# A change to a kernel

A Trainium2 kernel in raw Bass. Each change is traced through the code before it is run; then its result is given, and at the end why.

## The inputs

From the reference program:

~~~python
D_MODEL = 1024
BATCH = 1
SEQ = 512
DEPTH = 2
DEC_BATCH = 8
DEC_SEQ = 1
PAST_LEN = 4096
PAGE_SIZE = 128
N_EVEN = (DEPTH + 1) // 2
N_ODD = DEPTH // 2
D_POOL = D_MODEL // 2
POOL_WINDOWS = (2, 4, 8, 16)
N_POOL_GROUPS = len(POOL_WINDOWS)
POOL_GROUP_DIM = D_POOL // N_POOL_GROUPS
POOL_HIST = max(POOL_WINDOWS) - 1
D_CONV = D_MODEL // 2
CONV_WIDTH = 3
CONV_HIST = CONV_WIDTH - 1
D_IN_EVEN = D_POOL + 3 * D_CONV
D_SGU = D_MODEL
CHUNK = 128
N_SGU_HEADS = 8
SGU_HEAD_DIM = D_SGU // N_SGU_HEADS
N_GROUPS = 4
EXPERTS_PER_GROUP = 4
N_EXPERTS = N_GROUPS * EXPERTS_PER_GROUP
TOP_K = 2
D_EXPERT = 512
EPS = 1e-6
kernel_name = "hybrid_pool_conv_sgu_hmoe_step"
_drawn_inputs = setup_inputs
def setup_inputs(seed: int = 0) -> dict:
    key = jax.random.key(seed)
    ks = jax.random.split(key, 24)
    f32 = jnp.float32
    def nrm(k, shape, scale):
        return jax.random.normal(k, shape, f32) * scale
    return {
        "x_prompt": nrm(ks[0], (BATCH, SEQ, D_MODEL), 1.0),
        "x_sample": nrm(ks[1], (DEC_BATCH, DEC_SEQ, D_MODEL), 1.0),
        "state_pool": nrm(ks[2], (N_EVEN, DEC_BATCH, POOL_HIST, D_POOL), 1.0),
        "state_conv": nrm(ks[3], (N_EVEN, DEC_BATCH, CONV_HIST, D_CONV), 1.0),
        "norm_mix": 1.0 + nrm(ks[4], (DEPTH, D_MODEL), 0.05),
        "w_in_even": nrm(ks[5], (N_EVEN, D_MODEL, D_IN_EVEN), D_MODEL ** -0.5),
        "w_pool": nrm(ks[6], (N_EVEN, N_POOL_GROUPS, POOL_GROUP_DIM, POOL_GROUP_DIM), POOL_GROUP_DIM ** -0.5),
        "pool_scale": 1.0 + nrm(ks[7], (N_EVEN, D_POOL), 0.1),
        "conv_w": nrm(ks[8], (N_EVEN, CONV_WIDTH, D_CONV), CONV_WIDTH ** -0.5),
        "w_out_even": nrm(ks[9], (N_EVEN, D_POOL + D_CONV, D_MODEL), (D_POOL + D_CONV) ** -0.5),
        "w_in_odd": nrm(ks[10], (N_ODD, D_MODEL, 2 * D_SGU), D_MODEL ** -0.5),
        "sgu_norm": 1.0 + nrm(ks[11], (N_ODD, D_SGU), 0.05),
        "w_sgu": nrm(ks[12], (N_ODD, N_SGU_HEADS, CHUNK, CHUNK), CHUNK ** -0.5),
        "b_sgu": 1.0 + nrm(ks[13], (N_ODD, N_SGU_HEADS, CHUNK), 0.1),
        "w_out_odd": nrm(ks[14], (N_ODD, D_SGU, D_MODEL), D_SGU ** -0.5),
        "norm_ffn": 1.0 + nrm(ks[15], (DEPTH, D_MODEL), 0.05),
        "w_router_group": nrm(ks[16], (DEPTH, D_MODEL, N_GROUPS), D_MODEL ** -0.5),
        "b_router_group": nrm(ks[17], (DEPTH, N_GROUPS), 0.01),
        "w_router_expert": nrm(ks[18], (DEPTH, D_MODEL, N_EXPERTS), D_MODEL ** -0.5),
        "b_router_expert": nrm(ks[19], (DEPTH, N_EXPERTS), 0.01),
        "w_gate": nrm(ks[20], (DEPTH, N_EXPERTS, D_MODEL, D_EXPERT), D_MODEL ** -0.5),
        "w_up": nrm(ks[21], (DEPTH, N_EXPERTS, D_MODEL, D_EXPERT), D_MODEL ** -0.5),
        "w_down": nrm(ks[22], (DEPTH, N_EXPERTS, D_EXPERT, D_MODEL), D_EXPERT ** -0.5),
        "norm_final": 1.0 + nrm(ks[23], (D_MODEL,), 0.05),
    }
def setup_inputs(seed=0):
    import zlib
    import numpy as np
    out = dict(_drawn_inputs(seed))
    spreads = {}
    factors = {'b_router_group': 6.733, 'b_router_expert': 4.366}
    for name, (base, spread) in spreads.items():
        noise = np.random.default_rng([zlib.crc32(name.encode()), seed]).standard_normal(out[name].shape)
        drawn = base * np.exp(spread * noise) if base else spread * noise
        out[name] = __import__('jax').numpy.asarray(drawn.astype(out[name].dtype))
    for name, factor in factors.items():
        out[name] = (out[name] * factor).astype(out[name].dtype)
    return out
~~~

## The kernel

This version passes the check below. Parts that the changes do not touch are left out, as marked.

~~~python
from contextlib import ExitStack
import concourse.bass as bass
from concourse import mybir
F32 = mybir.dt.float32
BF16 = mybir.dt.bfloat16
I32 = mybir.dt.int32
U32 = mybir.dt.uint32
ALU = mybir.AluOpType
ACT = mybir.ActivationFunctionType
AX_X = mybir.AxisListType.X
P = 128
D = 1024
SEQ = 512
NS = 8
T = SEQ + NS
PARTS = [(0, 2 * P), (2 * P, T)]
NT = 5
ROWS = [P, P, P, P, NS]
KC = D // P
NG, EPG = 4, 4
NE = NG * EPG
DE = 512
FC = DE // P
PH, CH = 15, 2
# ... lines 25 to 31 stand in the diff
BIG = -3.0e38
def need(eng, sem, count):
    if isinstance(count, int) and count <= 0:
        return
    eng.wait_ge(sem, count)
class Chain:
    def __init__(self, eng, sem):
        self.eng, self.sem, self.n = eng, sem, 0
    def __call__(self, ins):
        self.n += 1
        ins.then_inc(self.sem, 1)
        self.eng.wait_ge(self.sem, self.n)
def trunk(nc, x_prompt, x_sample, state_pool, state_conv, norm_mix, w_in_even, w_pool, pool_scale,
# ... lines 45 to 47 left out
    with ExitStack() as ctx:
        def sb(name, shape, dt=F32):
            return ctx.enter_context(nc.sbuf_tensor(name, shape, dt))
        def sem(name):
# ... lines 52 to 58 stand in the diff
        arena_a = sb("arena_a", [P, 16 * T])
        arena_b = sb("arena_b", [P, KC * T])
        arena_c = sb("arena_c", [P, NT * D])
        ident = sb("ident", [P, P])
# ... lines 63 to 66 left out
        pairs_b = sb("pairs_b", [P, NT, NE], BF16)
# ... lines 68 to 72 left out
        wr = sb("wr", [P, 2, KC, NG + NE])
        br = sb("br", [P, 2, NG + NE])
        per_layer = sb("per_layer", [P, 4 * P + 4 * NS * (PH + CH)])
        wpool_sb = per_layer[:, 0:512].rearrange("p (g d) -> p g d", g=4)
# ... lines 77 to 83 stand in the diff
        rs = sb("rs", [P, 5, NT])
        lg = sb("lg", [P, NT, NG + NE])
        lg2 = sb("lg2", [P, NT * 5, 4])
# ... lines 87 to 89 left out
        best = sb("best", [P, 3, NT * 5])
        ex = sb("ex", [P, NT, 2 * NG])
        ex2 = sb("ex2", [P, NT, NG])
# ... lines 93 to 106 stand in the diff
        jidx = sb("jidx", [P, MAX_OVER])
        thr = sb("thr", [P, 4])
        thr2 = sb("thr2", [P, 4])
        valid = sb("valid", [P, NT])
        table_f = sb("table_f", [P, 2 * TABLE + 1])
        table = sb("table", [P, 2 * TABLE + 1], I32)
# ... lines 113 to 123 left out
        xg = [arena_a[:, k * D:(k + 1) * D] for k in range(2)]
        xgT = arena_a[:, 2048:3072].rearrange("p (c s) -> p c s", c=KC)
        act_g = arena_a[:, 3072:3584]
        hid = arena_a[:, 3584:4096]
        hidT = arena_a[:, 4096:4608].rearrange("p (c s) -> p c s", c=FC)
        yg = [arena_a[:, k * D:(k + 1) * D] for k in range(8)]
        hT = arena_b[:, :].rearrange("p (c t) -> p c t", c=KC)
# ... lines 131 to 133 left out
        xs = arena_c[:, :].rearrange("p (j d) -> p j d", j=NT)
# ... lines 135 to 139 left out
        zeros = arena_c[:, 4608:5120]
        ps = ctx.enter_context(nc.psum_tensor("ps", [P, 8, 512], F32))
        def bank2(b):
            return ps[:, b:b + 2, :].rearrange("p b n -> p (b n)")
        ld_x = [sem(f"ld_x{j}") for j in range(NT)]
        ld_vec, ld_hist, ld_ws, ld_small = sem("ld_vec"), sem("ld_hist"), sem("ld_ws"), sem("ld_small")
        ld_g = [sem("ld_gsgu"), sem("ld_bsgu"), sem("ld_gfin")]
        ld_in = [[sem(f"ld_in{l}{q}") for q in range(4)] for l in range(2)]
        ld_out = [[sem(f"ld_out{l}{h}") for h in range(2)] for l in range(2)]
        ld_w = [[[sem(f"ld_w{l}{k}{p}") for p in range(2)] for k in range(3)] for l in range(2)]
        const_step, consts = sem("const_step"), sem("consts")
        dve_step = sem("dve_step")
        tails = sem("tails")
        vec_t, vec_e = sem("vec_t"), sem("vec_e")
        sq_done, rt_done, rc_done, xs_done = sem("sq_done"), sem("rt_done"), sem("rc_done"), sem("xs_done")
        tr_done, ev_d, ev_a = sem("tr_done"), sem("ev_d"), sem("ev_a")
        mm_done, mm_free = sem("mm_done"), sem("mm_free")
        z_done, conv_done, dif_done, yb_done = sem("z_done"), sem("conv_done"), sem("dif_done"), sem("yb_done")
        pool_mm, ya_done = sem("pool_mm"), sem("ya_done")
        ost_t, ost_e = sem("ost_t"), sem("ost_e")
        wo_done, x_upd = sem("wo_done"), sem("x_upd")
        vt_done, v_cp, v_sq, v_rt, vn_done = sem("vt_done"), sem("v_cp"), sem("v_sq"), sem("v_rt"), sem("vn_done")
        mix_mm, mix_done = sem("mix_mm"), sem("mix_done")
# ... lines 163 to 175 stand in the diff
        y_add, results_in = sem("y_add"), sem("results_in")
        fin_done, fin_st = sem("fin_done"), sem("fin_st")
        QUARTERS = [[2, 3, 0, 1], [2, 3, 0, 1]]
# ... lines 179 to 188 left out
        experts = [[expert_view(w, l) for w in (w_gate, w_up, w_down)] for l in range(2)]
        def load_pairs(eng):
            return NE // 2 + eng.value_load(table[0:1, 2 * TABLE:2 * TABLE + 1], min_val=0,
                                            max_val=MAX_OVER // 2)
        def run_blocks(eng, l, body):
            eng.wait_ge(slots_ok, l + 1)
# ... lines 195 to 205 left out
        def small_loads(sp):
            sp.dma_start(raw_hist, state_pool[0].rearrange("b t c -> (b t) c")).then_inc(ld_hist, 16)
            sp.dma_start(raw_chist, state_conv[0].rearrange("b t c -> (b t) c")).then_inc(ld_hist, 16)
            sp.dma_start(raw_ws, w_sgu[0].rearrange("h t s -> t h s")).then_inc(ld_ws, 16)
            sp.dma_start(wpool_sb[:, :, :], w_pool[0].rearrange("g c d -> c g d")).then_inc(ld_small, 16)
            for l in range(2):
                sp.dma_start(wr[:, l, :, 0:NG], w_rg[l].rearrange("(c p) e -> p c e", p=P)).then_inc(ld_small, 16)
                sp.dma_start(wr[:, l, :, NG:], w_re[l].rearrange("(c p) e -> p c e", p=P)).then_inc(ld_small, 16)
            sp.dma_start(br[:, :, 0:NG], b_rg.partition_broadcast(P)).then_inc(ld_small, 16)
            sp.dma_start(br[:, :, NG:], b_re.partition_broadcast(P)).then_inc(ld_small, 16)
# ... lines 216 to 218 left out
        def _(sp):
            xp = x_prompt[0].rearrange("(j p) d -> j p d", p=P)
            for j in range(NT):
                src = xp[j] if j < 4 else x_sample.rearrange("b s d -> (b s) d")
                sp.dma_start(x[0:ROWS[j], j, :], src).then_inc(ld_x[j], 16)
            def projections(l, w_in, w_out):
                for n in range(4):
                    if l == 1:
# ... lines 227 to 232 stand in the diff
                        small_loads(sp)
                for h in range(2):
                    if l == 1:
                        sp.wait_ge(moe[0]["y_mm"], 2 * pairs - 1 + h)
                    sp.dma_start(as_kn(half_buf[h], KC),
                                 w_out[0].rearrange("(c p) n -> p c n", p=P)[:, :, h * 512:(h + 1) * 512]
                                 ).then_inc(ld_out[l][h], 16)
            def load_weights(l, k, par, src):
                sp.dma_start(as_kn(wbuf[k][par], KC if k < 2 else FC), src).then_inc(ld_w[l][k][par], 16)
# ... lines 242 to 253 stand in the diff
                    for par in range(2):
                        b = 2 * i + par
                        e = sp.value_load(table[0:1, bass.ds(b, 1)], min_val=0, max_val=NE - 1)
                        for k, used in enumerate(("h1_mm", "h3_mm", "y_mm")):
                            sp.wait_ge(m[used], b - 1)
                            load_weights(l, k, par, experts[l][k][bass.ds(e, 1)].rearrange(
                                "a p c n -> (a p) c n"))
                return pairs
            projections(0, w_in_even, w_out_even)
# ... lines 263 to 268 stand in the diff
            step(pool.memset(ident[:, :], 0.0))
            step(pool.affine_select(out=ident[:, :], in_=ident[:, :], compare_op=ALU.not_equal, fill=1.0,
                                    base=0, pattern=[[-1, P]], channel_multiplier=1))
            step(pool.memset(ones[:, :], 1.0))
            pool.affine_select(out=before_b[:, :], in_=ones[:, :], compare_op=ALU.is_gt, fill=0.0,
                               base=0, pattern=[[1, P]], channel_multiplier=-1)
            pool.memset(ones_b[:, :], 1.0)
            pool.memset(zero16[:, :], 0.0)
            pool.affine_select(out=upto[:, :], in_=ones[:, :], compare_op=ALU.is_ge, fill=0.0,
                               base=0, pattern=[[1, P]], channel_multiplier=-1)
            flt = dict(allow_small_or_imprecise_dtypes=True)
            pool.memset(eps[:, :], EPS)
            pool.memset(ss[:, :, :], 1.0)
            pool.memset(lg[:, :, :], 0.0)
            pool.iota(pri[:, :], [[-1, 4]], base=4, channel_multiplier=0, **flt)
# ... lines 284 to 289 stand in the diff
            step(pool.affine_select(out=valid[:, NT - 1:NT], in_=ones[:, 0:1], compare_op=ALU.is_gt,
                                    fill=0.0, base=NS, pattern=[[0, 1]], channel_multiplier=-1))
# ... lines 292 to 301 stand in the diff
                m = moe[l]
                if l == 1:
                    pool.dma_start(g_sgu, sgu_norm[0].partition_broadcast(P)).then_inc(ld_g[0], 16)
                    pool.wait_ge(mm_done, 64)
# ... lines 306 to 331 stand in the diff
                    pool.wait_ge(m["y_a"], b)
                    pool.dma_start(yrows[bass.ds((b - 1) * P, P), :], yo[1 - par]
                                   ).then_inc(m["st_y"][1 - par], 16)
# ... lines 335 to 341 left out
                pool.wait_ge(m["ld_x"][0], 16 * pairs + 16)
                pool.sem_inc(results_in, 1)
                pool.wait_ge(results_in, l + 1)
                for j in range(NT):
                    for k in range(2):
                        q = 2 * j + k
                        if q >= 8:
# ... lines 349 to 355 stand in the diff
            def transpose_tile(ph, j, src, first_bank):
                for c in range(KC):
                    last = pe.transpose(ps[:, first_bank + c // 4, (c % 4) * P:(c % 4) * P + ROWS[j]],
                                        src[0:ROWS[j], c * P:(c + 1) * P], ident[0:ROWS[j], 0:ROWS[j]])
                return last
            def normed_tile(ph, j):
                n = NT * ph + j
# ... lines 363 to 368 stand in the diff
                for q in range(4):
                    w = as_kn(quarter_buf[q], KC)
                    pe.wait_ge(ld_in[l][q], 16)
                    for part, (t0, t1) in enumerate(PARTS):
# ... lines 373 to 375 left out
                        for mcol in range(4):
# ... lines 377 to 380 left out
                            last.then_inc(mm_done, 1)
                            n += 1
                            extra(n - 32 * l)
            def project_out(l, ready):
                for h in range(2):
                    pe.wait_ge(ld_out[l][h], 16)
                for j in range(NT):
# ... lines 388 to 395 left out
                    last.then_inc(wo_done, 1)
# ... lines 397 to 421 left out
            def experts_blocks(l):
                m = moe[l]
                def rows_T(b, par):
                    pe.wait_ge(m["ld_x"][par], 16 * (before_x + 1))
# ... lines 426 to 428 left out
                    last.then_inc(m["xT_mm"], 1)
                def up(kind, bank, b, par, i, done):
                    pe.wait_ge(ld_w[l][kind][par], 16 * (before_same(b, par, i) + 1))
# ... lines 432 to 436 left out
                def hidden_T(b):
# ... lines 438 to 441 left out
                    last.then_inc(m["hT_mm"], 1)
                def down(b, par, n):
                    pe.wait_ge(ld_w[l][2][par], 16 * n)
                    need(pe, m["hT_e"], b + 1)
                    need(pe, m["y_d"], b)
                    need(pe, m["y_a"], b)
                    w = as_kn(wbuf[2][par], FC)
                    for k in range(FC):
                        for h in range(2):
# ... lines 451 to 456 stand in the diff
                    nonlocal before_x
                    first = isinstance(b, int) and b == 0
                    pe.wait_ge(m["xT_d"], b + 1)
                    pe.wait_ge(m["xT_a"], b + 1)
                    need(pe, m["silu"], b)
# ... lines 462 to 467 stand in the diff
                        before_x = (b + 1) // 2 if isinstance(b, int) else i
                        rows_T(b + 1, 1 - par)
                    if not first:
                        down(b - 1, 1 - par, (b + 1) // 2 if isinstance(b, int) else i)
# ... lines 472 to 483 left out
            pe.wait_ge(vec_e, 2)
# ... lines 485 to 543 left out
            for j in range(NT):
                pe.wait_ge(vn_done, j + 1)
                need(pe, mix_done, j - 1)
                for h in range(NH):
                    rhs = wsT[:, h, :] if j < 4 else wdiag[:, h, :]
                    last = pe.matmul(ps[:, 4 + 2 * (j % 2) + h // 4, (h % 4) * P:(h % 4) * P + ROWS[j]],
                                     xs[0:ROWS[j], j, h * P:(h + 1) * P], rhs, start=True, stop=True,
                                     skip_group_check=True)
# ... lines 552 to 560 left out
        def _(act):
# ... lines 562 to 573 left out
            def evacuate(ph, j, dst):
                n = NT * ph + j
                row = (0, 2, 1, 3)[ph]
                act.wait_ge(tr_done, n + 1)
                for c in range(4, KC):
                    last = act.activation(dst[:, c, tok(j)],
                                          ps[:, 5 + 2 * (j % 2), (c - 4) * P:(c - 4) * P + ROWS[j]],
                                          ACT.Copy, scale=vecT[:, c, row:row + 1])
                last.then_inc(ev_a, 1)
# ... lines 583 to 601 left out
            def experts_blocks(l):
                m = moe[l]
                row = 2 + l
                def rows_T(b):
# ... lines 606 to 609 left out
                    last.then_inc(m["xT_a"], 1)
                def result(b, par, stored):
                    act.wait_ge(m["y_mm"], b + 1)
                    need(act, m["st_y"][par], 16 * stored)
                    act.copy(yo[par][:, 512:1024], ps[:, 3, :]).then_inc(m["y_a"], 1)
                rows_T_first = True
                def body(b, par, i, last):
# ... lines 617 to 620 left out
                    act.wait_ge(m["h1_mm"], b + 1)
                    need(act, m["hid"], b)
                    act.activation(act_g, ps[:, 0, :], ACT.Silu).then_inc(m["silu"], 1)
                    if not last:
                        act.wait_ge(m["h3_mm"], b + 1)
# ... lines 626 to 629 left out
                result(2 * pairs - 1, 1, pairs - 1)
            for j in range(NT):
                act.wait_ge(ld_x[j], 16)
# ... lines 633 to 641 stand in the diff
                    act.wait_ge(ost_t, 1)
                    act.copy(ost_z, ps[0:CH + NS, 4, :]).then_inc(ost_e, 1)
                    act.wait_ge(ost_t, 2)
                    act.copy(ost_u, ps[0:PH + NS, 5, :]).then_inc(ost_e, 1)
                    act.wait_ge(ost_e, 2)
                    act.dma_start(conv_p[0, 0], ost_z[0:CH, :]).then_inc(out_st, 16)
                    act.dma_start(conv_s[0, :, CH - 1, :], ost_z[CH:CH + NS, :]).then_inc(out_st, 16)
                    act.dma_start(pool_p[0, 0], ost_u[0:PH, :]).then_inc(out_st, 16)
                    act.dma_start(pool_s[0, :, PH - 1, :], ost_u[PH:PH + NS, :]).then_inc(out_st, 16)
# ... lines 651 to 656 left out
                else:
# ... lines 658 to 661 left out
                    act.dma_start(v_p[0, 0], xs[:, 3, :]).then_inc(out_st, 16)
                    act.dma_start(v_s[0].rearrange("b s d -> (b s) d"), xs[0:NS, 4, :]).then_inc(out_st, 16)
                ph = 2 * l + 1
# ... lines 665 to 669 left out
                evacuate(ph, NT - 1, rT)
                exponentials(l)
                experts_blocks(l)
                if l == 0:
# ... lines 674 to 681 stand in the diff
                act.activation(junk[r, :], x[r, j, :], ACT.Square, accum_out=ss[r, 4, j:j + 1]).then_inc(v_sq, 1)
# ... lines 683 to 696 stand in the diff
            def scale_rows(ph, j):
                n = NT * ph + j
                r = slice(0, ROWS[j])
                dve.wait_ge(rt_done, n + 1)
                dve.reciprocal(rs[r, ph, j:j + 1], rt[r, ph, j:j + 1]).then_inc(rc_done, 1)
                dve.wait_ge(rc_done, n + 1)
                dve.tensor_scalar(xs[r, j, :], x[r, j, :], rs[r, ph, j:j + 1], None, ALU.mult
                                  ).then_inc(xs_done, 1)
            def gain(row, n):
                return vecT[:, 0:4, row:row + 1].to_broadcast([P, 4, n])
            def evacuate(ph, j, dst):
                n = NT * ph + j
                row = (0, 2, 1, 3)[ph]
                dve.wait_ge(tr_done, n + 1)
                src = ps[:, 4 + 2 * (j % 2), :].rearrange("p (c t) -> p c t", c=4)[:, :, 0:ROWS[j]]
                dve.tensor_tensor(dst[:, 0:4, tok(j)], src, gain(row, ROWS[j]), ALU.mult).then_inc(ev_d, 1)
            def bc(ap, shape):
                return ap.to_broadcast(shape)
            def first_best(src, top, onehot):
                s = [P, 5 * NT, 4]
                step(dve.tensor_reduce(top, src, AX_X, ALU.max))
                step(dve.tensor_tensor(eq[:, :, :], src, bc(top.unsqueeze(2), s), ALU.is_equal))
# ... lines 719 to 724 stand in the diff
                first_best(lg[:, :, :].rearrange("p t (a j) -> p (t a) j", j=4), best[:, 0, :], flat[0])
                step(dve.tensor_tensor(goh[:, :, :], oh[:, 0, :, 0, :],
                                       bc(valid[:, :].unsqueeze(2), [P, NT, NG]), ALU.mult))
# ... lines 728 to 731 left out
                for k in range(2):
                    step(dve.tensor_tensor(sel[:, k, :, :].rearrange("p t (g j) -> p t g j", g=NG),
                                           bc(goh[:, :, :].unsqueeze(3), s16), oh[:, k, :, 1:5, :], ALU.mult))
                dve.tensor_tensor(pairs_b[:, :, :], sel[:, 0, :, :], sel[:, 1, :, :], ALU.add).then_inc(rank_in, 1)
                tops = [best[:, k, :].rearrange("p (t a) -> p t a", t=NT) for k in range(2)]
                step(dve.tensor_tensor(ex[:, :, 0:NG], lg[:, :, 0:NG], bc(tops[0][:, :, 0:1], [P, NT, NG]),
# ... lines 738 to 757 stand in the diff
                step(dve.tensor_reduce(ov, th, AX_X, ALU.add))
                step(dve.tensor_tensor_scan(ocs, ov, zero16[:, :], 0.0, ALU.add, ALU.add))
                step(dve.tensor_tensor(oex, ocs, ov, ALU.subtract))
                sO = [P, MAX_OVER, NE]
                jb = bc(jidx[:, :].unsqueeze(2), sO)
                step(dve.tensor_tensor(over[:, :, :], bc(oex.unsqueeze(1), sO), jb, ALU.is_le))
                step(dve.tensor_tensor(over2[:, :, :], bc(ocs.unsqueeze(1), sO), jb, ALU.is_gt))
# ... lines 765 to 794 stand in the diff
                step(dve.reciprocal(top, total))
                step(dve.tensor_tensor(ex2[:, :, :], ex[:, :, NG:], goh[:, :, :], ALU.mult))
                step(dve.tensor_reduce(e2, ex2[:, :, :], AX_X, ALU.add))
                step(dve.tensor_scalar(both, e2, 1.0, None, ALU.add))
# ... lines 799 to 801 left out
            def experts_blocks(l):
                m = moe[l]
                def rows_T(b):
                    need(dve, m["xT_mm"], b + 1)
                    src = ps[:, 5, :].rearrange("p (c s) -> p c s", c=4)
                    dve.tensor_tensor(xgT[:, 0:4, :], src, gain(2 + l, P), ALU.mult).then_inc(m["xT_d"], 1)
                def hidden_T(b):
                    dve.wait_ge(m["hT_mm"], b + 1)
                    need(dve, m["y_mm"], b)
                    dve.tensor_copy(hidT.rearrange("p c s -> p (c s)"), ps[:, 4, :]).then_inc(m["hT_e"], 1)
                def result(b, par, stored):
                    dve.wait_ge(m["y_mm"], b + 1)
                    need(dve, m["st_y"][par], 16 * stored)
                    dve.tensor_copy(yo[par][:, 0:512], ps[:, 2, :]).then_inc(m["y_d"], 1)
                started = False
                def body(b, par, i, last):
                    nonlocal started
                    first = isinstance(b, int) and b == 0
# ... lines 820 to 823 left out
                        hidden_T(b - 1)
                    dve.wait_ge(m["silu"], b + 1)
                    dve.wait_ge(m["h3_mm"], b + 1)
                    need(dve, m["hT_mm"], b)
# ... lines 828 to 835 stand in the diff
            def combine(l, j):
                r = slice(0, ROWS[j])
                dve.wait_ge(ld_y[l][j], 32)
                for k in range(2):
# ... lines 840 to 842 left out
                    dve.scalar_tensor_tensor(out=x[r, j, :], in0=yg[(2 * j + k) % 8][r, :],
                                             scalar=gates[r, k, j:j + 1], in1=x[r, j, :],
                                             op0=ALU.mult, op1=ALU.add).then_inc(y_add, 1)
            def add_projection(l, j):
                r = slice(0, ROWS[j])
                dve.wait_ge(wo_done, NT * l + j + 1)
                dve.tensor_tensor(x[r, j, :], x[r, j, :], bank2(2 * (j % 2))[r, :], ALU.add).then_inc(x_upd, 1)
            def logits(l, j):
                r = slice(0, ROWS[j])
                dve.wait_ge(lg_mm, NT * l + j + 1)
                dve.tensor_tensor(lg[r, j, :], ps[r, (4, 6)[j % 2], 0:NG + NE], br[r, l, :], ALU.add
                                  ).then_inc(lg_done, 1)
            def after_projection(l):
# ... lines 856 to 867 stand in the diff
                dve.wait_ge(lg_done, NT * (l + 1))
                route(l)
            dve.wait_ge(consts, 1)
            dve.wait_ge(vec_t, 1)
            dve.tensor_copy(vecT[:, 0:4, :].rearrange("p c v -> p (c v)"), ps[:, 0, 0:4 * NV]).then_inc(vec_e, 1)
            dve.tensor_copy(vecT[:, 4:KC, 0:5],
                            ps[:, 0, 4 * NV:KC * NV].rearrange("p (c v) -> p c v", v=NV)[:, :, 0:5]
                            ).then_inc(vec_e, 1)
            for j in range(NT):
                dve.wait_ge(ld_x[j], 16)
                scale_rows(0, j)
                if j >= 1:
                    if j == 1:
                        dve.wait_ge(vec_e, 2)
# ... lines 882 to 885 left out
            dve.tensor_copy(chistT.rearrange("p g b t -> p (g b t)"),
                            ps[:, 5, 0:4 * NS * CH]).then_inc(vec_e, 1)
            dve.wait_ge(vec_t, 3)
            dve.tensor_tensor(wsT[:, :, :], ps[:, 6:8, :].rearrange("p b (h t) -> p (b h) t", h=4),
                              bc(upto[:, :].unsqueeze(1), [P, NH, P]), ALU.mult).then_inc(vec_e, 1)
# ... lines 891 to 901 left out
            for g in range(4):
                dve.wait_ge(mm_free, 12 + g + 1)
                z, acc = pT[:, 12 + g, :], pT[:, 8 + g, :]
                dve.tensor_tensor(z, acc, z, ALU.mult).then_inc(z_done, 1)
# ... lines 906 to 913 left out
            for g, win in enumerate(WINDOWS):
# ... lines 915 to 929 left out
                step(dve.tensor_tensor(hs2[:, g, :], hs[:, g, :], u[:, SEQ:T], ALU.add))
                dve.scalar_tensor_tensor(out=dif[:, g, SEQ:T], in0=hs2[:, g, :], scalar=1.0 / win,
                                         in1=u[:, SEQ:T], op0=ALU.mult, op1=ALU.subtract).then_inc(dif_done, 1)
            for g in range(4):
# ... lines 934 to 949 stand in the diff
                dve.tensor_copy(xs[r, j, :], bank2(4 + 2 * (j % 2))[r, :]).then_inc(v_cp, 1)
            dve.wait_ge(v_rt, 1)
            step(dve.reciprocal(rs[:, 4, :], rt[:, 4, :]))
            dve.wait_ge(ld_g[0], 16)
            for j in range(NT):
                r = slice(0, ROWS[j])
                dve.scalar_tensor_tensor(out=xs[r, j, :], in0=xs[r, j, :], scalar=rs[r, 4, j:j + 1],
                                         in1=g_sgu[r, :], op0=ALU.mult, op1=ALU.mult).then_inc(vn_done, 1)
            dve.wait_ge(ld_g[1], 16)
            dve.wait_ge(mm_free, 64)
            for j in range(NT):
# ... lines 961 to 967 left out
                dve.tensor_tensor(pT[:, 0:8, tok(j)], pT[:, 0:8, tok(j)], mx, ALU.mult).then_inc(mix_done, 1)
            dve.wait_ge(out_st, 16 * 6)
# ... lines 970 to 972 left out
            def finish(j):
# ... lines 974 to 976 left out
                dve.scalar_tensor_tensor(out=x[r, j, :], in0=x[r, j, :], scalar=rs[r, 4, j:j + 1],
                                         in1=g_fin[r, :], op0=ALU.mult, op1=ALU.mult).then_inc(fin_done, 1)
# ... lines 979 to 1005 left out
~~~

## The check

Each version is built for the chip and then run in the instruction-level simulator with its race detector on. The run must end, and the outputs must be finite and agree with the reference within bounds. A version can fail by a data race, a semaphore race, a deadlock, NaN or inf, wrong values, a read of memory that it has not written, or a refusal by the build. The simulator fills memory that was never written with NaN and refuses most reads of bytes that still belong to an earlier tile.

## Change 1, to the kernel above

~~~diff
--- before.py
+++ after.py
@@ -25,7 +25,6 @@
 WINDOWS = (2, 4, 8, 16)
 NH = 8
 EPS = 1e-6
-PAIRS = 2 * T
 MAX_OVER = 8
 MAX_BLOCKS = NE + MAX_OVER
 TABLE = MAX_BLOCKS + 2
@@ -52,7 +51,7 @@
             return ctx.enter_context(nc.semaphore(name))
         def dram(name, shape):
             return nc.dram_tensor(name, shape, F32, kind="Internal").ap()
-        xrows = dram("xrows", (PAIRS + P, D))
+        xrows = dram("xrows", (T, D))
         yrows = dram("yrows", (MAX_BLOCKS * P, D))
         wbuf = [[sb(f"wbuf_{k}{p}", [P, 4096]) for p in range(2)] for k in ("gate", "up", "down")]
         x = sb("x", [P, NT, D])
@@ -77,7 +76,6 @@
         histT = per_layer[:, 512:992].rearrange("p (g b t) -> p g b t", g=4, b=NS)
         chistT = per_layer[:, 992:1056].rearrange("p (g b t) -> p g b t", g=4, b=NS)
         g_sgu = per_layer[:, 0:D]
-        junk = sb("junk", [P, D], BF16)
         eps = sb("eps", [P, 1])
         ss = sb("ss", [P, 5, NT])
         rt = sb("rt", [P, 5, NT])
@@ -93,14 +91,21 @@
         r1 = sb("r1", [P, 5, NT])
         sel = sb("sel", [P, 2, NT, NE])
         prod = sb("prod", [P, 2, NT, NE])
-        rows = sb("rows", [P, 2, NT, NE])
-        c16 = sb("c16", [P, 8, NE])
+        rows = sb("rows", [P, NT, NE])
+        rank1 = sb("rank1", [P, NT, NE])
+        count1 = sb("count1", [P, P])
+        tok_id = sb("tok_id", [P, NT, 2], BF16)
+        onehot = sb("onehot", [P, 2, NT, P], BF16)
+        junk = onehot[:, :, :, :].rearrange("p a j s -> p (a j s)")[:, 0:D]
+        ids_f = sb("ids_f", [P, 2])
+        ids = sb("ids", [P, 2], U32)
+        c16 = sb("c16", [P, 5, NE])
         zero16 = sb("zero16", [P, NE])
-        over = sb("over", [P, MAX_OVER, NE])
+        over = prod[:, :, :, :].rearrange("p k t e -> p (k t) e")[:, 0:MAX_OVER, :]
         over2 = sb("over2", [P, MAX_OVER, NE])
         o8 = sb("o8", [P, 4, MAX_OVER])
-        slots_f = sb("slots_f", [P, 4, NT])
-        slots = sb("slots", [P, 4, NT], U32)
+        slots_f = sb("slots_f", [P, 2, NT])
+        slots = sb("slots", [P, 2, NT], U32)
         gates = sb("gates", [P, 2, NT])
         pri = sb("pri", [P, 4])
         eidx = sb("eidx", [P, NE])
@@ -163,13 +168,13 @@
         out_st, state_st = sem("out_st"), sem("state_st")
         lg_mm, lg_done = sem("lg_mm"), sem("lg_done")
         ex_in, ex_out = sem("ex_in"), sem("ex_out")
-        rank_in, rank_mm, xslots_ok, slots_ok = (
-            sem("rank_in"), sem("rank_mm"), sem("xslots_ok"), sem("slots_ok"))
+        rank_in, rank_mm, slots_ok, xs_st = sem("rank_in"), sem("rank_mm"), sem("slots_ok"), sem("xs_st")
         moe = []
         for l in range(2):
             moe.append({k: sem(f"m{l}_{k}") for k in (
-                "scat", "xT_mm", "xT_d", "xT_a", "h1_mm", "silu", "h3_mm", "hid", "hT_mm", "hT_e",
+                "onehot", "id_mm", "ids_f", "ids", "xT_mm", "xT_d", "xT_a", "h1_mm", "silu", "h3_mm", "hid", "hT_mm", "hT_e",
                 "y_mm", "y_d", "y_a")})
+            moe[l]["turn"] = sem(f"m{l}_turn")
             moe[l]["ld_x"] = [sem(f"m{l}_ld_x{p}") for p in range(2)]
             moe[l]["st_y"] = [sem(f"m{l}_st_y{p}") for p in range(2)]
         ld_y = [[sem(f"ld_y{l}{j}") for j in range(NT)] for l in range(2)]
@@ -227,6 +232,9 @@
                         m = moe[0]
                         last = [2 * pairs - 1, 2 * pairs - 1, 2 * pairs, 2 * pairs][n]
                         sp.wait_ge((m["h1_mm"], m["h3_mm"])[n % 2], last)
+                        if n == 2:
+                            for j in range(NT):
+                                sp.wait_ge(ld_y[0][j], 32)
                     sp.dma_start(as_kn(quarter_buf[n], KC), in_cols(w_in, QUARTERS[l][n])
                                  ).then_inc(ld_in[l][n], 16)
                     if l == 0 and n == 0:
@@ -242,12 +250,16 @@
             def experts_of(l):
                 m = moe[l]
                 for par in range(2):
-                    for k in range(3):
-                        if k < 2:
-                            sp.wait_ge(mm_done, 32 * l + 8 * (2 * par + k) + 8)
-                        else:
-                            sp.wait_ge(wo_done, NT * (l + 1))
+                    for k in range(2):
+                        sp.wait_ge(mm_done, 32 * l + 8 * (2 * par + k) + 8)
                         load_weights(l, k, par, experts[l][k][par])
+                for j in range(NT):
+                    sp.wait_ge(xs_done, NT * (2 * l + 1) + j + 1)
+                    sp.dma_start(xrows[j * P:j * P + ROWS[j], :], xs[0:ROWS[j], j, :]).then_inc(xs_st, 16)
+                sp.wait_ge(wo_done, NT * (l + 1))
+                sp.wait_ge(m["ld_x"][1], 16)
+                for par in range(2):
+                    load_weights(l, 2, par, experts[l][2][par])
                 sp.wait_ge(slots_ok, l + 1)
                 pairs = load_pairs(sp)
                 with sp.Fori(1, pairs) as i:
@@ -263,6 +275,14 @@
             pairs = experts_of(0)
             projections(1, w_in_odd, w_out_odd)
             experts_of(1)
+            yp = y_prompt[0].rearrange("(j p) d -> j p d", p=P)
+            for j in range(NT):
+                sp.wait_ge(fin_done, j + 1)
+                dst = yp[j] if j < 4 else y_sample.rearrange("b s d -> (b s) d")
+                sp.dma_start(dst, x[0:ROWS[j], j, :]).then_inc(fin_st, 16)
+            sp.wait_ge(fin_st, 16 * NT)
+            sp.wait_ge(out_st, 16 * 6)
+            sp.wait_ge(state_st, 32)
         @block.gpsimd
         def _(pool):
             step = Chain(pool, const_step)
@@ -284,6 +304,9 @@
             pool.iota(eidx[:, :], [[1, NE]], base=0, channel_multiplier=0, **flt)
             pool.iota(jidx[:, :], [[1, MAX_OVER]], base=0, channel_multiplier=0, **flt)
             pool.iota(thr[:, :], [[P, 4]], base=P, channel_multiplier=0, **flt)
+            pool.iota(count1[:, :], [[1, P]], base=1, channel_multiplier=0, **flt)
+            pool.iota(tok_id[:, :, 0], [[0, NT]], base=0, channel_multiplier=1, **flt)
+            pool.iota(tok_id[:, :, 1], [[P, NT]], base=0, channel_multiplier=0, **flt)
             pool.iota(thr2[:, :], [[2, 4]], base=0, channel_multiplier=0, **flt)
             pool.memset(valid[:, :], 1.0)
             step(pool.memset(table_f[:, :], 0.0))
@@ -292,10 +315,9 @@
             pool.sem_inc(consts, 1)
             pool.wait_ge(tr_done, NT)
             step(pool.memset(zeros, 0.0))
-            for rows0, n in [(xrows[PAIRS:PAIRS + P, :], 1), (yrows[NE * P:, :], MAX_OVER)]:
-                for k in range(n):
-                    pool.dma_start(rows0[k * P:(k + 1) * P, :].rearrange("p (h d) -> p h d", h=2),
-                                   zeros.unsqueeze(1).to_broadcast([P, 2, 512])).then_inc(tails, 16)
+            for k in range(NE, MAX_BLOCKS):
+                pool.dma_start(yrows[k * P:(k + 1) * P, :].rearrange("p (h d) -> p h d", h=2),
+                               zeros.unsqueeze(1).to_broadcast([P, 2, 512])).then_inc(tails, 16)
             pool.dma_start(pool_s[0, :, 0:PH - 1, :], state_pool[0, :, 1:PH, :]).then_inc(state_st, 16)
             pool.dma_start(conv_s[0, :, 0:1, :], state_conv[0, :, 1:2, :]).then_inc(state_st, 16)
             for l in range(2):
@@ -306,26 +328,23 @@
                     pool.dma_start(arena_b[:, 0:1024],
                                    b_sgu[0].rearrange("h t -> (h t)").partition_broadcast(P)
                                    ).then_inc(ld_g[1], 16)
-                pool.wait_ge(xslots_ok, l + 1)
-                for j in range(NT):
-                    for k in range(2):
-                        pool.indirect_dma_start(
-                            out=xrows[:, :],
-                            out_offset=bass.IndirectOffsetOnAxis(ap=slots[0:ROWS[j], k, j:j + 1], axis=0),
-                            in_=xs[0:ROWS[j], j, :], in_offset=None).then_inc(m["scat"], 16)
-                pool.wait_ge(m["scat"], 16 * 2 * NT)
+                def gather_rows(b, par):
+                    pool.wait_ge(m["ids"], b + 1)
+                    if not isinstance(b, int):
+                        pool.sem_inc(m["turn"], 1)
+                    pool.indirect_dma_start(
+                        out=xg[par], out_offset=None, in_=xrows[:, :],
+                        in_offset=bass.IndirectOffsetOnAxis(ap=ids[:, par:par + 1], axis=0)
+                    ).then_inc(m["ld_x"][par], 16)
+                pool.wait_ge(xs_st, 16 * NT * (l + 1))
+                gather_rows(0, 0)
+                gather_rows(1, 1)
                 if l == 1:
                     pool.dma_start(g_fin, norm_final.partition_broadcast(P)).then_inc(ld_g[2], 16)
-                def load_rows(b, par):
-                    r = pool.value_load(table[0:1, bass.ds(TABLE + b, 1)], min_val=0, max_val=PAIRS)
-                    pool.dma_start(xg[par], xrows[bass.ds(r, P), :]).then_inc(m["ld_x"][par], 16)
-                pool.wait_ge(slots_ok, l + 1)
-                load_rows(0, 0)
-                load_rows(1, 1)
                 def body(b, par, i, last):
                     if not last:
                         pool.wait_ge(m["xT_mm"], b + 1)
-                        load_rows(b + 2, par)
+                        gather_rows(b + 2, par)
                     if isinstance(b, int) and b == 0:
                         return
                     pool.wait_ge(m["y_d"], b)
@@ -349,7 +368,7 @@
                             pool.wait_ge(y_add, 2 * NT * l + q - 7)
                         pool.indirect_dma_start(
                             out=yg[q % 8][0:ROWS[j], :], out_offset=None, in_=yrows[:, :],
-                            in_offset=bass.IndirectOffsetOnAxis(ap=slots[0:ROWS[j], 2 + k, j:j + 1],
+                            in_offset=bass.IndirectOffsetOnAxis(ap=slots[0:ROWS[j], k, j:j + 1],
                                                                 axis=0)).then_inc(ld_y[l][j], 16)
         @block.tensor
         def _(pe):
@@ -363,6 +382,8 @@
                 pe.wait_ge(xs_done, n + 1)
                 need(pe, ev_d, n - 1)
                 need(pe, ev_a, n - 1)
+                if ph % 2:
+                    need(pe, lg_done, NT * (ph // 2) + j - 1 if j >= 2 else 0)
                 transpose_tile(ph, j, xs[:, j, :], 4 + 2 * (j % 2)).then_inc(tr_done, 1)
             def project_in(l, extra):
                 n = 32 * l
@@ -451,6 +472,15 @@
                             last = pe.matmul(ps[:, 2 + h, :], hidT[:, k, :], w[:, k, h * 512:(h + 1) * 512],
                                              start=(k == 0), stop=(k == FC - 1))
                     last.then_inc(m["y_mm"], 1)
+                def numbers(b, par):
+                    pe.wait_ge(m["onehot"], b + 1)
+                    need(pe, m["ids_f"], b)
+                    for j in range(NT):
+                        last = pe.matmul(ps[:, 7, 4 * par:4 * par + 2], onehot[:, par, j, :], tok_id[:, j, :],
+                                         start=(j == 0), stop=(j == NT - 1), skip_group_check=True)
+                    last.then_inc(m["id_mm"], 1)
+                numbers(0, 0)
+                numbers(1, 1)
                 before_x = 0
                 rows_T(0, 0)
                 def body(b, par, i, last):
@@ -462,6 +492,8 @@
                     up(0, 0, b, par, i, "h1_mm")
                     if not first:
                         hidden_T(b - 1)
+                    if not last:
+                        numbers(b + 2, par)
                     need(pe, m["hid"], b)
                     up(1, 1, b, par, i, "h3_mm")
                     if not last:
@@ -633,9 +665,11 @@
                 if j == 0:
                     act.wait_ge(consts, 1)
                 root(0, j, x[0:ROWS[j], j, :])
-            act.wait_ge(vec_e, 2)
-            for j in range(NT):
-                evacuate(0, j, hT)
+                if j == 1:
+                    act.wait_ge(vec_e, 2)
+                if j >= 1:
+                    evacuate(0, j - 1, hT)
+            evacuate(0, NT - 1, hT)
             for l in range(2):
                 take_projection(l, ACT.Copy if l == 0 else ACT.Gelu_apprx_tanh)
                 if l == 0:
@@ -674,8 +708,9 @@
                     for j in range(NT):
                         act.wait_ge(y_add, 2 * (j + 1))
                         root(2, j, x[0:ROWS[j], j, :])
-                    for j in range(NT):
-                        evacuate(2, j, hT)
+                        if j >= 1:
+                            evacuate(2, j - 1, hT)
+                    evacuate(2, NT - 1, hT)
             for j in range(NT):
                 r = slice(0, ROWS[j])
                 act.wait_ge(y_add, 2 * NT + 2 * (j + 1))
@@ -683,14 +718,6 @@
                 act.wait_ge(v_sq, NT + j + 1)
                 act.activation(rt[r, 4, j:j + 1], ss[r, 4, j:j + 1], ACT.Sqrt, bias=eps[r, :], scale=1.0 / D
                                ).then_inc(v_rt, 1)
-            yp = y_prompt[0].rearrange("(j p) d -> j p d", p=P)
-            for j in range(NT):
-                act.wait_ge(fin_done, j + 1)
-                dst = yp[j] if j < 4 else y_sample.rearrange("b s d -> (b s) d")
-                act.dma_start(dst, x[0:ROWS[j], j, :]).then_inc(fin_st, 16)
-            act.wait_ge(fin_st, 16 * NT)
-            act.wait_ge(out_st, 16 * 6)
-            act.wait_ge(state_st, 32)
         @block.vector
         def _(dve):
             step = Chain(dve, dve_step)
@@ -719,6 +746,25 @@
                 step(dve.tensor_tensor(eq[:, :, :], eq[:, :, :], bc(pri[:, :].unsqueeze(1), s), ALU.mult))
                 step(dve.tensor_reduce(best[:, 2, :], eq[:, :, :], AX_X, ALU.max))
                 step(dve.tensor_tensor(onehot, eq[:, :, :], bc(best[:, 2, :].unsqueeze(2), s), ALU.is_equal))
+            def one_hot(l, b, par, e=None):
+                m = moe[l]
+                need(dve, m["id_mm"], b - 1)
+                s = [P, NT, P]
+                if e is None:
+                    e, first = b, 0.0
+                else:
+                    first = table_f[:, bass.ds(TABLE + b, 1)]
+                dve.scalar_tensor_tensor(out=onehot[:, par, :, :], in0=bc(rank1[:, :, bass.ds(e, 1)], s),
+                                         scalar=first, in1=bc(count1[:, :].unsqueeze(1), s),
+                                         op0=ALU.subtract, op1=ALU.is_equal).then_inc(m["onehot"], 1)
+            def token_numbers(l, b, par):
+                m = moe[l]
+                dve.wait_ge(m["id_mm"], b + 1)
+                need(dve, m["xT_mm"], b - 1)
+                dve.tensor_reduce(ids_f[:, par:par + 1], ps[:, 7, 4 * par:4 * par + 2], AX_X, ALU.add
+                                  ).then_inc(m["ids_f"], 1)
+                dve.wait_ge(m["ids_f"], b + 1)
+                dve.tensor_copy(ids[:, par:par + 1], ids_f[:, par:par + 1]).then_inc(m["ids"], 1)
             def route(l):
                 s16 = [P, NT, NG, EPG]
                 flat = [oh[:, k, :, :, :].rearrange("p t a j -> p (t a) j") for k in range(2)]
@@ -738,20 +784,19 @@
                                        ALU.subtract))
                 dve.tensor_tensor(ex[:, :, NG:], tops[1][:, :, 1:5], tops[0][:, :, 1:5], ALU.subtract
                                   ).then_inc(ex_in, 1)
-                csum, xoff, ov, ocs, oex, big, dlt, xo2 = (c16[:, k, :] for k in range(8))
+                ov, ocs, oex, big, dlt = (c16[:, k, :] for k in range(5))
                 dve.wait_ge(rank_mm, l + 1)
                 cnt = ps[:, 5, 0:NE]
                 rank = ps[:, 4, 0:NT * NE].rearrange("p (t e) -> p t e", t=NT)
                 sE = [P, NT, NE]
                 s2 = [P, 2, NT, NE]
-                step(dve.tensor_tensor_scan(csum, cnt, zero16[:, :], 0.0, ALU.add, ALU.add))
-                step(dve.tensor_tensor(xoff, csum, cnt, ALU.subtract))
-                step(dve.tensor_tensor(rows[:, 0, :, :], rank, bc(xoff.unsqueeze(1), sE), ALU.add))
-                step(dve.tensor_tensor(prod[:, :, :, :], sel[:, :, :, :], bc(rows[:, 0, :, :].unsqueeze(1), s2),
-                                       ALU.mult))
-                step(dve.tensor_reduce(slots_f[:, 0:2, :], prod[:, :, :, :], AX_X, ALU.add))
-                dve.tensor_copy(slots[:, 0:2, :], slots_f[:, 0:2, :]).then_inc(xslots_ok, 1)
-                dve.wait_ge(xslots_ok, l + 1)
+                step(dve.scalar_tensor_tensor(out=rank1[:, :, :], in0=rank, scalar=1.0, in1=pairs_b[:, :, :],
+                                              op0=ALU.add, op1=ALU.mult))
+                one_hot(l, 0, 0)
+                one_hot(l, 1, 1)
+                token_numbers(l, 0, 0)
+                token_numbers(l, 1, 1)
+                one_hot(l, 2, 0)
                 th = over[:, 0:4, :].rearrange("p a e -> p (a e)").rearrange("p (e a) -> p e a", e=NE)
                 step(dve.tensor_tensor(th, bc(cnt.unsqueeze(2), [P, NE, 4]),
                                        bc(thr[:, :].unsqueeze(1), [P, NE, 4]), ALU.is_gt))
@@ -765,30 +810,29 @@
                 step(dve.tensor_tensor(over[:, :, :], over[:, :, :], over2[:, :, :], ALU.mult))
                 step(dve.tensor_tensor(over2[:, :, :], over[:, :, :], bc(eidx[:, :].unsqueeze(1), sO), ALU.mult))
                 step(dve.tensor_reduce(table_f[:, NE:NE + MAX_OVER], over2[:, :, :], AX_X, ALU.add))
-                step(dve.scalar_tensor_tensor(out=xo2, in0=oex, scalar=-float(P), in1=xoff,
-                                              op0=ALU.mult, op1=ALU.add))
-                step(dve.tensor_tensor(over2[:, :, :], over[:, :, :], bc(xo2.unsqueeze(1), sO), ALU.mult))
+                step(dve.tensor_tensor(over2[:, :, :], over[:, :, :], bc(oex.unsqueeze(1), sO), ALU.mult))
                 step(dve.tensor_reduce(o8[:, 0, :], over2[:, :, :], AX_X, ALU.add))
                 step(dve.tensor_reduce(o8[:, 1, :], over[:, :, :], AX_X, ALU.add))
-                step(dve.tensor_scalar(o8[:, 2, :], jidx[:, :], 1.0, float(P), ALU.add, ALU.mult))
-                step(dve.tensor_tensor(o8[:, 3, :], o8[:, 1, :], o8[:, 2, :], ALU.mult))
-                step(dve.tensor_tensor(table_f[:, TABLE + NE:TABLE + MAX_BLOCKS], o8[:, 0, :], o8[:, 3, :], ALU.add))
-                step(dve.tensor_copy(table_f[:, 0:NE], eidx[:, :]))
-                step(dve.tensor_copy(table_f[:, TABLE:TABLE + NE], xoff))
+                step(dve.scalar_tensor_tensor(out=o8[:, 2, :], in0=jidx[:, :], scalar=1.0, in1=o8[:, 1, :],
+                                              op0=ALU.add, op1=ALU.mult))
+                step(dve.tensor_tensor(o8[:, 3, :], o8[:, 2, :], o8[:, 0, :], ALU.subtract))
+                step(dve.tensor_scalar(table_f[:, TABLE + NE:TABLE + MAX_BLOCKS], o8[:, 3, :], float(P), None,
+                                       ALU.mult))
                 step(dve.tensor_tensor(o8[:, 0, 0:4], bc(ocs[:, NE - 1:NE], [P, 4]), thr2[:, :], ALU.is_gt))
                 step(dve.tensor_reduce(table_f[:, 2 * TABLE:], o8[:, 0, 0:4], AX_X, ALU.add))
+                step(dve.tensor_copy(table_f[:, 0:NE], eidx[:, :]))
                 step(dve.tensor_copy(table[:, :], table_f[:, :]))
                 step(dve.tensor_scalar(big, oex, float(NE - 1), float(P), ALU.add, ALU.mult))
                 step(dve.scalar_tensor_tensor(out=dlt, in0=eidx[:, :], scalar=float(P), in1=big,
                                               op0=ALU.mult, op1=ALU.subtract))
-                yr = rows[:, 1, :, :]
+                yr = rows[:, :, :]
                 step(dve.tensor_scalar(yr, rank, float(P), None, ALU.is_lt))
                 step(dve.tensor_tensor(yr, yr, bc(dlt.unsqueeze(1), sE), ALU.mult))
                 step(dve.tensor_tensor(yr, rank, yr, ALU.add))
                 step(dve.tensor_tensor(yr, yr, bc(big.unsqueeze(1), sE), ALU.add))
                 step(dve.tensor_tensor(prod[:, :, :, :], sel[:, :, :, :], bc(yr.unsqueeze(1), s2), ALU.mult))
-                step(dve.tensor_reduce(slots_f[:, 2:4, :], prod[:, :, :, :], AX_X, ALU.add))
-                dve.tensor_copy(slots[:, 2:4, :], slots_f[:, 2:4, :]).then_inc(slots_ok, 1)
+                step(dve.tensor_reduce(slots_f[:, :, :], prod[:, :, :, :], AX_X, ALU.add))
+                dve.tensor_copy(slots[:, :, :], slots_f[:, :, :]).then_inc(slots_ok, 1)
                 dve.wait_ge(ex_out, l + 1)
                 total, top, e2, both, share = (r1[:, k, :] for k in range(5))
                 step(dve.tensor_reduce(total, ex[:, :, 0:NG], AX_X, ALU.add))
@@ -828,8 +872,12 @@
                     dve.tensor_tensor(hid, act_g, ps[:, 1, :], ALU.mult).then_inc(m["hid"], 1)
                     if not last:
                         rows_T(b + 1)
+                        token_numbers(l, b + 2, par)
                     if not first:
                         result(b - 1, 1 - par, (b - 1) // 2 if isinstance(b, int) else i - 1)
+                    if not last:
+                        e = dve.value_load(table[0:1, bass.ds(b + 3, 1)], min_val=0, max_val=NE - 1)
+                        one_hot(l, b + 3, 1 - par, e)
                 pairs = run_blocks(dve, l, body)
                 hidden_T(2 * pairs - 1)
                 result(2 * pairs - 1, 1, pairs - 1)
@@ -856,12 +904,11 @@
                 ph = 2 * l + 1
                 for j in range(NT):
                     add_projection(l, j)
+                    scale_rows(ph, j)
                     if j >= 1:
-                        scale_rows(ph, j - 1)
                         evacuate(ph, j - 1, rT)
                     if j >= 2:
                         logits(l, j - 2)
-                scale_rows(ph, NT - 1)
                 evacuate(ph, NT - 1, rT)
                 logits(l, NT - 2)
                 logits(l, NT - 1)
@@ -934,16 +981,18 @@
                 dve.wait_ge(mm_free, 28 + g + 1)
                 dve.tensor_tensor(pT[:, 4 + g, :], pT[:, 4 + g, :], pT[:, 8 + g, :], ALU.mult).then_inc(yb_done, 1)
             dve.wait_ge(out_st, 16 * 4)
-            dve.wait_ge(tails, 16 * (1 + MAX_OVER))
+            dve.wait_ge(tails, 16 * MAX_OVER)
             after_projection(0)
             experts_blocks(0)
             for j in range(NT):
                 combine(0, j)
                 if j >= 1:
                     scale_rows(2, j - 1)
+                if j >= 2:
+                    evacuate(2, j - 2, hT)
             scale_rows(2, NT - 1)
-            for j in range(NT):
-                evacuate(2, j, hT)
+            evacuate(2, NT - 2, hT)
+            evacuate(2, NT - 1, hT)
             for j in range(NT):
                 r = slice(0, ROWS[j])
                 dve.wait_ge(vt_done, j + 1)
~~~

### Trace

1. The diff, in order.
 - Constants: `PAIRS` goes; `xrows` shrinks to (T, D) = 520 rows.
 - SBUF: `junk` becomes a view of the new bf16 `onehot`; `rows`, `c16`, `slots` shrink; `over` becomes a view of `prod`; `rank1`, `count1`, `tok_id`, `ids_f`, `ids` are new.
 - Semaphores: `xslots_ok` and `scat` go; `xs_st`, `onehot`, `id_mm`, `ids_f`, `ids`, `turn` arrive.
 - SP: an extra wait on `ld_y[0]`; `xrows` stored from `xs`; down weights moved after `ld_x[1]`; final stores moved from ACT.
 - Pool: iotas, 8 tail DMAs, gather through `ids` instead of a scatter.
 - PE: `numbers` into bank 7, an `lg_done` wait in `normed_tile`.
 - ACT: evacuations interleaved with roots.
 - DVE: `one_hot`, `token_numbers`, new table values, reordered `scale_rows` and `evacuate`.

2. Values of the one-hot. `rank1 = (rank+1)*pairs_b` is 0 for an unrouted token and rank+1 otherwise. Block b, `first` 0: `rank1 - 0 == count1[s]`, count1 = 1..128. Unrouted 0 matches nothing. For an overflow block, `first = P*((j+1)*flag - oex)`: with oex=0, j=0 this is 128, so ranks 128..255 match. For j=1, oex=0: 256. For oex=1, j=1: 128. An unused block has flag 0 and o8[:,0]=0, so first=0 and e=0; it repeats expert 0's first rows, whose results land in an unread block. Correct.

3. Token numbers. `tok_id[:, :, 0]` is the partition 0..127 and `[:, :, 1]` is 128j up to 512, each exact in bf16. The matmul contracts over tokens p, giving [slot, 2] in `ps[:, 7, 4*par:4*par+2]`, and the reduce adds the two. An empty slot gives 0, so row 0 of xrows. All ids are below 520 provided invalid tokens on tile 4 are excluded: `pairs_b` comes from `sel`, which comes from `goh`, multiplied by `valid`. Rows 8..127 of tile 4 give rank1 = 0 if rank is finite; `ones_b`/`before_b` matmuls make it so. At most one match per slot holds. With two experts per token in the same group, rank is per expert. Closed.

4. Are operands legal? The scalar `first` may be the float 0.0 or a [P,1] AP at a register offset. `table_f` is [P, 2*TABLE+1] and is filled on all partitions from `ps[:,5,0:NE]` counts. `TABLE + b` with b up to 2*pairs-1 ≤ 23 is within. `bc(rank1[:, :, bass.ds(e, 1)], s)` broadcasts [P,5,1] to [P,5,128], and `count1` broadcasts through a middle dim. The output is bf16 SBUF. All start at partition 0. Legal.

5. Trips of `one_hot`. Prologue: 0, 1, then 2 in buffer 0. `one_hot(2)` needs `id_mm >= 1`, and `token_numbers(1)` already waited 2. In body b: `token_numbers(b+2, par)`, then `one_hot(b+3, 1-par)` with `need id_mm >= b+2`. Body 0: `token_numbers(2,0)` waits id_mm 3, then `one_hot(3,1)` from `table[3]`. Final pair: is `last` true on both trips? The peeled bodies are unprinted; `not last` in Pool also gates `gather_rows(b+2)`, so both b = 2*pairs-2 and 2*pairs-1 must be last for gathers; but `rows_T(b+1)` is inside `if not last` in DVE and PE, which must run for b = 2*pairs-2. So `last` marks only b = 2*pairs-1, and body 2*pairs-2 gathers block 2*pairs. The old `load_rows(b + 2, par)` had the same shape, and the later wait is `m["ld_x"][0], 16 * pairs + 16`, which counts that extra gather. With b = 2*pairs-2 the `one_hot(b+3)` makes block 2*pairs+1, never consumed. Maximum b+3 = 25 = TABLE-1, since TABLE = 26; `table_f` there is zeroed by the Pool memset. `TABLE + b` = 51, below 2*TABLE. In bounds.

6. PE and DVE order inside a body. PE body b: `up` gate, `hidden_T(b-1)`, `numbers(b+2)` needing onehot b+3 and ids_f b+2, then `up` h3. DVE's one-hots at entry to body 0 total 3, meeting numbers(2). Body b adds the (b+4)th, serving numbers(b+3) in body b+1. ids_f at body b: b+2 made. DVE `token_numbers(b+2)` waits id_mm b+3, which PE issues before h3_mm, already awaited. `hid` precedes it. `need xT_mm b+1`: rows_T(b+1) on DVE waited b+2. No cycle.

7. `ids[par]` reuse: `xT_mm >= b-1` for block b means block b-2 was transposed, so its gather ended. ids_f overwrite is behind `wait_ge ids_f`, yet the copy that reads ids_f for b-2 must have finished: xT_mm of b-2 implies gather of b-2, hence `ids`. Closed by the same chain. For b=0,1 of layer 1, `ids` from layer 0: the stray gather of block 2*pairs is awaited by Pool's `ld_x[0]`, and y results follow through ld_y, y_add. Ordered.

8. Bank 7 conflict: matmul `numbers(1)` writes bank 7 while DVE reduces `numbers(0)` in the same bank? Prologue PE: numbers(0,0), then numbers(1,1) with `need(pe, m["ids_f"], 1)`. Thus PE holds until the read of block 0 ends. But DVE `one_hot(1)` precedes token_numbers(0); no hang. rows_T banks are 5 and, on ACT, unprinted; ACT's `rows_T` in the passing code reads a bank left out, and evacuation uses 5+2*(j%2) = 5 or 7. With rows_T's DVE half at bank 5, and `rows_T` likely laid out like `transpose_tile`, its second half is first_bank+1 = 6. Then bank 7 is unshared in the loop. Before the loop, bank 7 was last read by ACT `evacuate(ph, 3)`: ev_a 4 of the phase. `one_hot(0)` follows rank_mm, which follows all logits, which need rT from ev_a. Closed.

9. `junk` over `onehot`: 1280 elements, junk 1024. ACT Squares write junk in `root`. Layer 0 phase 1 squares precede rt_done, hence routing. Phase 2 squares wait y_add; one_hot's stray write at body 2*pairs-2 precedes on DVE, in order with its semaphores and y_add. PE's last read, numbers(2*pairs), precedes h3_mm. Phase 3 roots finish before xs_done. V squares wait y_add. The v_sq group likewise follows y_add. Closed; initial read never precedes a write.

10. `over` over `prod`: `th` is also in `over`. prod is used in route at the end; over's last read is `o8[:, 1]`, before the yr product. In-order with step waits. 8*16 = 128 ≤ 160. Closed.

11. `xrows` and `xs`: SP waits xs_done 5(2l+1)+j+1 and stores. xs is arena_c, holding `zeros` at 4608:5120 (tile 4 half): `tails` was awaited. Who overwrites xs next? half_buf/quarter views are unprinted, as is yo; loads for down weights wait `ld_x[1]` ≥ 16, after Pool's `xs_st` 80. Layer 1 xs stores rewrite xrows after layer 0's gathers: xs_done 16+ follows y_add. Arena_a `xg` is 0:2048, formerly pT; gathers now wait ids, which follows routing, hence wo_done. Layer 0 out_st 64 waited by DVE. Closed. In the layer-1 v path, `xs` is scaled by DVE phase 3 after `out_st 96`. Closed.

12. Does moving down weights make a cycle? SP waits ld_x[1], from gather 1, needing numbers(1), run before any `ld_w`. pe `experts_blocks` reaches numbers first. Gate weights wait mm_done only. Fine. SP's n==2 wait on ld_y[0][j] ≥ 32 for j up to 4: Pool's q ≥ 8 waits y_add 1.., DVE combine goes on. DVE's new `evacuate(2, j-2)` needs tr_done from PE, which needs xs_done and ACT; PE reaches phase 2 after its expert loop. Transposes of tile j ≥ 2 need ev_d n-1, i.e. evacuate of j-2: issued after combine(j). Tile 0 and 1 need only earlier phase. No cycle, provided hT (arena_b) is free of yg, which is arena_a.

13. `turn`: Pool `sem_inc` with no printed waiter, after `ids` wait; in a loop it only marks. xs_st counts 80 per layer; intermediate waits exist none: all five of layer 0 end before layer 1's begin. Pool's two gathers on ld_x[0] and ld_x[1] are separate semaphores, one in flight each.

14. PE's `normed_tile` wait: phase 1, j=2 needs lg_done 1; j=4 needs 3. DVE order: at j, add_projection, scale_rows(j), evacuate(j-1), logits(j-2). xs_done for j=2 precedes logits(0), which precedes needing tr(2). DVE evacuate(1) needs tr 1; then logits(0) needs lg_mm(0), which PE must issue before tile 2. PE's order there is in unprinted lines; logits banks (4,6)[j%2] are the transpose banks, so the wait guards reuse. The old DVE order also had logits(j-2) after scale_rows(j-1), evacuate(j-1); tile 2's xs came after logits(0), so PE already had to issue lg(0) before tile 2. For j=4: lg 3 means logits(2), issued at DVE trip j=4 after evacuate(3); PE would need lg(2) issued before tile 4, again as before. Closed.

15. No fault survives. The riskiest access is the register-indexed `one_hot` writing `onehot[par]` that PE still reads, closed by `need(dve, m["id_mm"], b - 1)`. The forecast is a pass, with residual doubt over the unprinted loop and PE lines.

Verdict before the run: it passes the check (chance of passing: 73 in 100).

### Result

The version failed with a data race.

~~~text
PsumBankConflict: PSUM bank conflict (core 0): PE WRITE(ps) and the earlier DVE READ(ps) both use PSUM bank 5, partitions 0-31, and nothing orders them: the earlier instruction is DVE instruction #174 and engine PE is only synchronized with DVE instructions through #170.
Prior Instruction I-3652 : DVE TensorTensor out=[dt.float32@prod_set:[[160, 128], [1, 64]]] in=[dt.float32@ps_set+2560:[[4096, 128], [1, 16], [0, 4]], dt.float32@thr_set:[[4, 128], [0, 16], [1, 4]]] op=AluOpType.is_gt  update:S[dve_step]++1
Current Instruction I-1300 :  PE Matmult wait:S[m0_ld_x0]>=16 out=[dt.float32@ps_set+2560:[[4096, 128], [1, 128]]] in=[dt.float32@ident_set:[[128, 128], [1, 128]], dt.float32@arena_a_set:[[8320, 128], [1, 128]]] start_tensor_calc=True stop_tensor_calc=True is_transpose=True tile_size=(128, 128) tile_position=(0, 0) 
~~~

## Trying a fix

The message sets a PE transpose into bank 5, waiting for `m0_ld_x0` at 16, against DVE #174, which reads `cnt` in bank 5 and compares it with `thr` into `th`. The transpose is block 0's `rows_T(0, 0)`. Counting back from #174: `one_hot(l, 2, 0)` is #173, block 1's id copy #172, its reduce #171, and block 0's id copy #170. That copy releases the gather, so PE knows DVE only through #170. Formerly the row load waited for `slots_ok`, behind every read of `cnt`; the change made it wait for `ids` instead. The read of `cnt` has to come before block 0's ids are released. It needs only `cnt` and `thr`, so it can move above `one_hot(l, 0, 0)`; a PE wait for `slots_ok` would tie the first transpose to the whole table. `rank` in bank 4 is read later, but PE's block bodies wait for `slots_ok` in `run_blocks`.

~~~diff
--- before.py
+++ after.py
@@ -793,4 +793,7 @@
                 step(dve.scalar_tensor_tensor(out=rank1[:, :, :], in0=rank, scalar=1.0, in1=pairs_b[:, :, :],
                                               op0=ALU.add, op1=ALU.mult))
+                th = over[:, 0:4, :].rearrange("p a e -> p (a e)").rearrange("p (e a) -> p e a", e=NE)
+                step(dve.tensor_tensor(th, bc(cnt.unsqueeze(2), [P, NE, 4]),
+                                       bc(thr[:, :].unsqueeze(1), [P, NE, 4]), ALU.is_gt))
                 one_hot(l, 0, 0)
                 one_hot(l, 1, 1)
@@ -798,7 +801,4 @@
                 token_numbers(l, 1, 1)
                 one_hot(l, 2, 0)
-                th = over[:, 0:4, :].rearrange("p a e -> p (a e)").rearrange("p (e a) -> p e a", e=NE)
-                step(dve.tensor_tensor(th, bc(cnt.unsqueeze(2), [P, NE, 4]),
-                                       bc(thr[:, :].unsqueeze(1), [P, NE, 4]), ALU.is_gt))
                 step(dve.tensor_reduce(ov, th, AX_X, ALU.add))
                 step(dve.tensor_tensor_scan(ocs, ov, zero16[:, :], 0.0, ALU.add, ALU.add))
~~~

`step` waits for the read of `cnt` before the first one-hot, so the chain through `ids`, the gather and `ld_x[0]` puts that read ahead of the transpose, in both layers. Nothing between the new place and the reduce into `ov` writes `over` or `prod`, and no semaphore count changes. The other half of the transposed rows likely goes to bank 6, which routing does not read. The doubt is a second fault that this early stop hid, in the loop or in left-out lines. Chance of passing: 77 in 100.

The patched version passed the check.

The run confirms that finishing `th` before the first one-hot cures the reported conflict in the simulator; the patched version was not run on a chip. No order is added beyond that, no semaphore count changes, and the early gathers stay. The first one-hots now come after `th` on DVE, so `th` can no longer overlap the first gathers. A PE wait for `slots_ok` before `rows_T(0, 0)` would be another place. Bank 6 for the other half of the rows is a guess at left-out lines. PE's call of `run_blocks`, on which the order for `rank` in bank 4 rests, also stands in left-out lines.

## Why change 1 failed

The deciding rule is in the Trainium skill's page "PSUM — Partial Sum Buffer": two engines may not access one bank × quadrant at the same time, so a semaphore has to order them. Before the change, `pool.wait_ge(slots_ok, l + 1)` stood ahead of `load_rows(0, 0)` and gave that order. `rows_T(0, 0)` precedes the block loop on PE, so the loop's own wait does not cover it. On a chip the same page gives `PSUM_COLLISION` and wrong read data; whether the gather usually hides it was not tested.

The trace in hindsight. Step 10 stopped short, though what it says of SBUF holds. It says of `th` only that "`th` is also in `over`" and closes on SBUF order within DVE; its PSUM operand `cnt` was never set against PE.

Step 8 did note "rows_T banks are 5", but tested only bank 7. Step 1 lists the gather through `ids` but omits the deleted `pool.wait_ge(slots_ok, l + 1)`, and no later step lists what that wait had protected. The diff prints the deletion, `gather_rows` waiting for `ids`, and `th` after `token_numbers(l, 1, 1)`; DVE's `rows_T` prints `ps[:, 5, :]`.

Step 8's "second half is first_bank+1 = 6" is not shown: it assumes that the experts' `rows_T` fills two neighbouring banks from 5, but the body of PE's `rows_T` and the bank that ACT's `rows_T` reads are left out. Step 4's bound of 23 for `b` is too low, as step 5's own count of 25 shows, but the access stays inside `table_f`. Step 15's "No fault survives" is false; the trace named no fault.

To carry over. When a change releases a consumer earlier by swapping one semaphore for another, list every PSUM access, read or write, that the old wait covered, and check its bank × quadrant against each access by another engine that the new release permits.
